# A change to a kernel

A Trainium2 kernel in raw Bass. Each change is traced through the code before it is run; then its result is given, and at the end why.

## The inputs

From the reference program:

~~~python
D_MODEL = 1024
BATCH = 1
SEQ = 256
DEPTH = 2
N_MIXERS = 2
N_A_LAYERS = (DEPTH + 1) // 2
N_B_LAYERS = DEPTH // 2
D_FF = ((8 * D_MODEL // 3 + 127) // 128) * 128
CHUNK = 128
A_DIM = 2 * D_MODEL
A_HEADS = 8
A_HEAD_DIM = A_DIM // A_HEADS
POOL_WINDOWS = (2, 4, 8, 16)
B_GROUPS = len(POOL_WINDOWS)
B_DIM = D_MODEL
B_GROUP_DIM = B_DIM // B_GROUPS
EPS = 1e-6
_first_inputs = first_inputs
_narrow_inputs = first_inputs
DEPTH_2 = 1
MLA_HEADS = 8
MLA_Q_RANK = 256
MLA_KV_RANK = 128
MLA_NOPE = 64
MLA_ROPE = 32
MLA_V = 64
ROPE_THETA = 10000.0
DSA_HEADS = 8
DSA_KV_HEADS = 2
DSA_HEAD_DIM = 64
IDX_HEADS = 8
IDX_DIM = 32
IDX_TOPK_MAX = 256
N_EXPERTS = 32
TOP_K = 4
D_EXPERT = D_MODEL
SWIGLU_ALPHA = 1.702
SWIGLU_LIMIT = 7.0
NORM_EPS = 1e-6
NEG_INF = -1e30
Q_BLOCK = 128
MOE_BLOCK = 128
MIX_WIDTH = MLA_HEADS * MLA_V + DSA_HEADS * DSA_HEAD_DIM
IN_WIDTH = sum(IN_SPLITS)
DEPTH_3 = 1
CHUNK_3 = 64
SB_HEAD_DIM = 64
SB_HEADS = D_MODEL // 128
SSM_WIDTH = D_MODEL // 2
def setup_inputs(seed=0):
    out = dict(first_inputs(seed))
    for name, value in second_inputs(seed + 1).items():
        if name != "x":
            out[name + "_2"] = value
    for name, value in third_inputs(seed + 2).items():
        if name != "x":
            out[name + "_3"] = value
    return out
def setup_inputs(seed=0):
    import zlib
    import numpy as np
    out = dict(_drawn_inputs(seed))
    spreads = {}
    factors = {'b_ada_2': 7.181,
     'g_pre_mix_2': 8.0,
     'g_post_mix_2': 8.0,
     'g_pre_ffn_2': 8.0,
     'g_post_ffn_2': 24.262,
     'g_q_a_2': 8.0,
     'g_kv_a_2': 8.0,
     'w_q_b_2': 4.879,
     'b_router_2': 8.0,
     'b_mlp1_2': 27.789,
     'b_mlp2_2': 64.0,
     'norm_mix_pre_3': 2.737,
     'norm_mix_post_3': 3.339,
     'b_gate_3': 26.876,
     'ssm_a_re_3': 64.0,
     'ssm_a_im_3': 44.136,
     'ssm_log_dt_3': 53.48,
     'ssm_b_re_3': 64.0,
     'ssm_b_im_3': 64.0,
     'ssm_c_re_3': 64.0,
     'ssm_c_im_3': 63.392,
     'ssm_b_glu_3': 39.221,
     'norm_xa_pre_3': 3.504,
     'norm_xa_post_3': 3.411,
     'norm_ffn_post_3': 3.904,
     'ffn_conv_b_3': 8.0}
    for name, (base, spread) in spreads.items():
        noise = np.random.default_rng([zlib.crc32(name.encode()), seed]).standard_normal(out[name].shape)
        drawn = base * np.exp(spread * noise) if base else spread * noise
        out[name] = jnp.asarray(drawn.astype(out[name].dtype))
    for name, factor in factors.items():
        out[name] = (out[name] * factor).astype(out[name].dtype)
    return out
~~~

## The kernel

This version passes the check below. Parts that the changes do not touch are left out, as marked.

~~~python
import math
from contextlib import ExitStack
import numpy as np
import concourse.bass as bass
from concourse import mybir
F32 = mybir.dt.float32
F32R = mybir.dt.float32r
I32 = mybir.dt.int32
U32 = mybir.dt.uint32
ALU = mybir.AluOpType
ACT = mybir.ActivationFunctionType
AX = mybir.AxisListType
P = 128
S = 256
D = 1024
DT = D // P
# ... lines 17 to 20 left out
HIGHS = 4
# ... lines 22 to 27 left out
    def __init__(self, nc, name, primed=0):
        self.sem, self.base = nc.alloc_semaphore(name), primed
    def __call__(self, n):
        return self.sem, self.base + n
    def done(self, n):
        self.base += n
class Steps:
    def __init__(self, nc, name, primed=0):
        self.sem, self.n, self.shift, self.eng = nc.alloc_semaphore(name), primed, 0, None
    def link(self, instruction):
        self.n += 1
        instruction.then_inc(self.sem, 1)
        self.eng.wait_ge(self.sem, self.n + self.shift)
    def loop(self, i, per):
        self.shift, self.at = i * per, self.n
# ... lines 43 to 51 left out
    def __init__(self, nc, memory, parts):
        self.memory, self.parts = memory, parts
        self.loaded = [nc.alloc_semaphore(f"slot{i}_loaded") for i in range(SLOTS)]
        self.used = [nc.alloc_semaphore(f"slot{i}_used") for i in range(SLOTS)]
        self.fills = [0] * SLOTS
        self.uses = [0] * SLOTS
        self.last = [None] * SLOTS
        self.next, self.limit = 0, SLOTS
    def slot(self, s):
        return self.memory[:, s * SLOT:(s + 1) * SLOT]
    def part(self, s):
        return self.parts[:, s * SLOT:(s + 1) * SLOT]
    def take(self, trips=1):
        s = self.next
        self.next = (s + 1) % self.limit
        fill = self.fills[s]
        self.fills[s] += trips
        return s, fill, self.last[s]
    def freed_by_use(self, s, trips=1):
        n = self.uses[s]
        self.uses[s] += trips
        self.last[s] = (self.used[s], n + trips)
        return n
    def freed_by(self, s, semaphore, value):
        self.last[s] = (semaphore, value)
    def vacant(self, eng, unit):
        if unit[2] is not None:
            eng.wait_ge(*unit[2])
# ... lines 80 to 82 left out
    def __init__(self, nc):
        self.ps = [nc.alloc_psum_tensor(f"bank{i}", [P, 512], F32) for i in range(8)]
        self.full = [nc.alloc_semaphore(f"bank{i}_full") for i in range(8)]
        self.free = [nc.alloc_semaphore(f"bank{i}_free") for i in range(8)]
        self.fulls = [0] * 8
        self.frees = [0] * 8
    def take(self, b, trips=1, signals=True):
        at = b, self.frees[b], self.fulls[b]
        self.frees[b] += trips
        if signals:
            self.fulls[b] += trips
        return at
    def vacant(self, eng, at):
        eng.wait_ge(self.free[at[0]], at[1] + 1)
    def ready(self, eng, at):
        eng.wait_ge(self.full[at[0]], at[2] + 1)
    def read(self, eng, at):
        eng.wait_ge(self.free[at[0]], at[1] + 2)
# ... lines 101 to 106 left out
        self.ring = Ring(nc, nc.alloc_sbuf_tensor("weight_slots", shape, F32), parts_view(nc, "weight_parts", shape))
# ... lines 108 to 110 left out
        self.banks = Banks(nc)
        self.ps = self.banks.ps
# ... lines 113 to 116 left out
        self.ones = self.const("ones", P)
# ... lines 118 to 121 left out
        self.squares, self.squares_added = Signal(nc, "squares_written"), Signal(nc, "squares_added")
        self.taps, self.last_taps = Signal(nc, "taps_added"), Signal(nc, "last_taps_written")
        self.operand, self.rstd_written = Signal(nc, "operand_written"), Signal(nc, "rstd_written")
        self.rstd = nc.alloc_sbuf_tensor("late_rstd", [P, S + TB], F32)
        self.hidden, self.gelus = Signal(nc, "hidden_written"), Signal(nc, "gelu_written")
        self.weights = Signal(nc, "attention_weights_written")
# ... lines 128 to 130 left out
        self.scaled = Signal(nc, "operand_scaled")
        self.vsteps = Steps(nc, "vector_steps")
# ... lines 133 to 135 left out
    def col(self, name):
        return self.const(name, 1)
    def param(self, name, t=0, n=1):
        at = self.param_at[name] + t
        return self.params[:, bass.ds(at, n)]
def constant_table():
    at, parts = {}, []
    def add(name, a):
        at[name] = sum(p.shape[1] for p in parts)
        parts.append(np.broadcast_to(np.asarray(a, np.float32), (P, np.shape(a)[-1])))
# ... lines 146 to 169 left out
    def add(name, ap, pattern="(r p) -> r p"):
        rows.append((name, ap.rearrange(pattern, p=P)))
# ... lines 172 to 187 left out
def transpose_tokens(K, pe, src, banks, width=DT):
    nc = K.nc
    for j, at in enumerate(banks):
# ... lines 191 to 197 left out
def rmsnorm(K, src, dst, gain, tiles, shift=None, add_to=None, loads=None, modulation=None):
    nc = K.nc
    bank = K.banks.take(6)
# ... lines 201 to 259 left out
class LateNorm:
    def __init__(self, K, gain, bank=0, rows=False):
        self.K, self.gain, self.rows, self.at = K, gain, rows, K.banks.take(bank)
        self.width = S + TB * rows
    def square(self, act, squares):
        self.squares = squares
# ... lines 266 to 269 left out
        K, v = self.K, self.K.nc.vector
# ... lines 271 to 275 left out
        K, v = self.K, self.K.nc.vector
# ... lines 277 to 282 left out
    def await_operand(self, eng, tiles=DT):
        eng.wait_ge(*self.K.operand((tiles + 1) // 2))
    def sum_squares(self, pe, squares):
        K, b = self.K, self.at[0]
# ... lines 287 to 296 left out
        K, b = self.K, self.at[0]
# ... lines 298 to 300 left out
    def invert(self, dve):
        K = self.K
        K.banks.read(dve, self.at)
        K.nc.vector.reciprocal(K.rstd[:, 0:self.width], K.rstd[:, 0:self.width]).then_inc(K.rstd_written.sem, 1)
        dve.wait_ge(*K.rstd_written(1))
    def done(self):
        self.K.squares.done(4)
        self.K.squares_added.done(1)
        self.K.operand.done(4)
        self.K.rstd_written.done(1)
# ... lines 311 to 322 stand in the diff
        self.units, self.uses = [], []
        for u in range(tiles // 2):
            self.units.append(self.ring.take())
            self.uses.append(self.ring.freed_by_use(self.units[-1][0]))
    def issue(self, sp):
# ... lines 328 to 330 left out
        for u, unit in enumerate(self.units):
            self.ring.vacant(sp, unit)
            sp.dma_start(self.ring.slot(unit[0]).rearrange("p (t n) -> p t n", t=2), self.view[:, 2 * u:2 * u + 2, :])\
                .then_inc(self.ring.loaded[unit[0]], 16)
def dense_down(K, src, weights, finish, following=None, norm=None, part=None):
# ... lines 336 to 351 stand in the diff
        def _(sp):
            weights.issue(sp)
            if part is not None:
                part.load(sp, range(4))
            if following is not None:
# ... lines 357 to 375 stand in the diff
                if u == 1 and norm is not None and part is not None:
# ... lines 377 to 382 stand in the diff
                norm.square(act, squares)
            for u in range(1, count):
                if u > HIGHS:
                    act.wait_ge(ring.used[units[u - HIGHS][0]], uses[u - HIGHS] + 1)
                ring.arrived(act, units[u])
                write_high(K, high_place(K, (u - 1) % HIGHS), ring.slot(units[u][0]))
                if u == 1:
                    if norm is not None:
                        norm.await_operand(act)
                    write_high(K, high, src[:, 2:, :])
                    if norm is not None:
# ... lines 394 to 399 stand in the diff
            if norm is not None:
                norm.write_operand(dve)
                norm.add_squares(dve, squares)
            for u in range(1, count):
                slot = units[u][0]
                leave_low(K, dve, K.high_written(max(1, u + (u > 1))), ring.slot(slot), high_place(K, (u - 1) % HIGHS),
                          ring.part(slot))
                if u == 1:
                    leave_low(K, dve, K.high_written(2), src[:, 2:, :], high, low[:, :, :])
                    if norm is not None:
# ... lines 410 to 421 stand in the diff
            m = K.nc.tensor.matmul(K.ps[c // 2][:, (c % 2) * S:(c % 2 + 1) * S],
                                   slot[:, kk * D + c * P:kk * D + (c + 1) * P], moving(kk),
# ... lines 424 to 451 stand in the diff
    K.nc.scalar.activation(high, source, ACT.Copy).then_inc(K.high_written.sem, 1)
def leave_low(K, dve, count, place, high, low):
    dve.wait_ge(*count)
    K.nc.vector.tensor_tensor(low, place, high.bitcast(F32), ALU.subtract)\
        .then_inc(K.low_written.sem, 1)
def flat(x):
    return x.rearrange("p t s -> p (t s)")
def multiply_parts(K, out, stationary, moving, start, stop, **flags):
    parts = ((0, 0), (0, 1), (1, 0))
    for n, (a, b) in enumerate(parts):
        m = K.nc.tensor.matmul(out, stationary[a], moving[b], start=start and n == 0, stop=stop and n == 2, **flags)
    return m
class UpWeights:
    def __init__(self, K, weights, tiles=DT):
        self.ring, self.weights, self.width = K.ring, weights, tiles * 256
        self.units, self.issued = [K.ring.take() for _ in weights[:K.ring.limit]], False
# ... lines 468 to 474 left out
        unit = self.units[n]
# ... lines 476 to 478 left out
def dense_up(K, src, tiles, jobs, ahead_weights, norm, squares, beside=None, part=None):
    nc, ring, banks = K.nc, K.ring, K.banks
    ahead = 2
    width = tiles * 256
    units, out = ahead_weights.units, []
    first = len(units)
# ... lines 485 to 570 left out
def up_unit(K, src, slot, tiles, ps, by_token=False):
# ... lines 572 to 579 left out
def up_unit_by_parts(K, src, weights, tiles, ps, by_token=False):
# ... lines 581 to 591 left out
    def __init__(self, K, w_in):
        self.ring, self.view, self.issued = K.ring, w_in.rearrange("(t p) n -> p t n", p=P), False
        trips = (FF // 256 - 1) // 2
        self.units = [[K.ring.take(n) for _ in range(2)] for n in (1, trips, trips)]
# ... lines 596 to 602 left out
        for pair, units in enumerate(self.units):
# ... lines 604 to 606 left out
def feed_forward(K, ahead, w_out, middle, finish, norm, following=None, part=None):
    nc, ring, banks = K.nc, K.ring, K.banks
    pairs = FF // 256
    trips = (pairs - 1) // 2
    w_out_v = w_out.rearrange("(t p) n -> p t n", p=P)
    up_units, load_up = ahead.units, ahead.load
    def banks_of(units, first_bank, trips=1):
        at = []
        for unit, b in zip(units, (first_bank, first_bank + 1)):
# ... lines 616 to 622 left out
    down_trips = (pairs - 3) // HIGHS
    first_down, first_uses = [], []
    for _ in range(pairs - HIGHS * down_trips):
        first_down.append(ring.take())
        first_uses.append(ring.freed_by_use(first_down[-1][0]))
    loop_down, loop_uses = [], []
    for _ in range(HIGHS):
# ... lines 630 to 639 stand in the diff
        hid = stack.enter_context(nc.sbuf_tensor("hidden", shape, F32, allow_name_mangling=True))
        hid_low = parts_view(nc, f"hidden_low{K.vsteps.n}", shape)
# ... lines 642 to 646 left out
        squares = hid[:, FF // P - DT:, :]
# ... lines 648 to 656 left out
        def _(sp):
# ... lines 658 to 663 left out
            with sp.Fori(1, trips) as i:
                for b, (units, at) in enumerate(loop_up):
                    for g, (unit, bank) in enumerate(zip(units, at)):
                        column = sp.snap(i * 512 + ((1 + b) * 256 + g * FF))
                        sp.wait_ge(banks.full[bank[0]], i + bank[2])
# ... lines 669 to 672 left out
            if part is not None:
                last_up = loop_up[1][1][1]
                sp.wait_ge(banks.full[last_up[0]], last_up[2] + trips)
                part.load(sp, (2, 3))
            for i in range(1, down_trips):
                for u, (unit, uses) in enumerate(zip(loop_down, loop_uses)):
                    sp.wait_ge(ring.used[unit[0]], uses + i)
# ... lines 680 to 683 left out
        def _(pe):
            def up_parts(i, unit, bank, place, n):
                pe.wait_ge(*nth(K.low_written, i, 4, n))
# ... lines 687 to 699 stand in the diff
            first_unit(K, pe, ring.slot(gate[0]), K.ps[gate_bank[0]], norm, squares).then_inc(banks.full[gate_bank[0]], 1)
            up_parts(0, up, up_bank, 3, 2)
            if part is not None:
                part.turn(pe)
            with pe.Fori(0, trips) as i:
# ... lines 705 to 719 stand in the diff
                loaded(act, i, unit)
                write_high(K, high_place(K, place), ring.slot(unit[0]))
# ... lines 722 to 728 left out
            with act.Fori(0, trips) as i:
                for b, (units, at) in enumerate(loop_up):
                    for g in range(2):
                        bank = (at if b == 0 else first_up[1])[g]
                        act.wait_ge(banks.full[bank[0]], i + (bank[2] + b))
                        split(i, units[g], 2 * b + g)
                    middle.act(act, i, b, (first_up[1], loop_up[0][1])[b])
            for u, unit in enumerate(first_down):
                bank, n = (loop_up[0][1][1], trips) if u == 0 else (first_up[1][u - 1], trips + 1)
                act.wait_ge(banks.full[bank[0]], bank[2] + n)
# ... lines 739 to 741 left out
            with act.Fori(0, down_trips) as i:
                for u, (unit, uses) in enumerate(zip(loop_down, loop_uses)):
                    if u:
# ... lines 745 to 750 stand in the diff
            def split(i, per, n, unit, place):
                leave_low(K, dve, nth(K.high_written, i, per, n), ring.slot(unit[0]), high_place(K, place),
# ... lines 753 to 772 left out
            for u, unit in enumerate(first_down):
                split(0, 0, before_down + 1 + u, unit, 1 + u)
                if u == 0:
                    middle.dve(dve, trips, pairs - 1, 0, first_up[1])
                    middle.finish(dve, pairs - 1, 0, hid, hid_high, hid_low)
# ... lines 778 to 789 stand in the diff
    K.nc.vector.tensor_tensor(low[:, tiles, :], hid[:, tiles, :], high[:, tiles, :].bitcast(F32),
                              ALU.subtract).then_inc(K.hidden.sem, 1)
class SiluGate:
    links, between = 2, False
    def __init__(self, K, buffer):
        self.K, self.buf = K, buffer
    def act(self, act, i, b, at):
        K, (gate, gate_free, _) = self.K, at[0]
        act.wait_ge(K.banks.free[gate], i + (gate_free + 2))
        part = self.buf[:, b, 0:2, :]
        K.nc.scalar.activation(part, part, ACT.Silu).then_inc(K.gelus.sem, 1)
    def dve(self, dve, i, pair, b, at):
        K, banks, ((gate, _, gate_full), (up, _, up_full)) = self.K, self.K.banks, at
        dve.wait_ge(banks.full[gate], i + (gate_full + 1))
        scaled(K, self.buf[:, b, 0:2, :], K.ps[gate]).then_inc(banks.free[gate], 1)
        dve.wait_ge(banks.full[up], i + (up_full + 1))
        scaled(K, self.buf[:, b, 2:4, :], K.ps[up]).then_inc(banks.free[up], 1)
        dve.wait_ge(banks.free[up], i + (at[1][1] + 2))
    def finish(self, dve, pair, b, hid, high, low):
        K = self.K
        dve.wait_ge(K.gelus.sem, pair + (K.gelus.base + 1))
        K.vsteps.link(K.nc.vector.tensor_tensor(hid[:, bass.ds(pair * 2, 2), :], self.buf[:, b, 0:2, :], self.buf[:, b, 2:4, :],
                                                ALU.mult))
        split_hidden(K, pair, hid, high, low)
# ... lines 814 to 820 stand in the diff
    def __init__(self, K, buffer, scaled_pair):
        self.K, self.buf, self.scaled = K, buffer, scaled_pair
# ... lines 823 to 826 left out
    def act(self, act, i, b, at):
        K, nc, (up, up_free, _) = self.K, self.K.nc, at[1]
        pair = act.snap(i * 2 + b) if not isinstance(i, int) else i * 2 + b
        act.wait_ge(K.banks.free[up], i + (up_free + 2))
        for n, tile in enumerate(self.tiles(act, pair)):
            m = nc.scalar.activation(self.buf[:, b, n, :], self.scaled[:, n, :], ACT.Identity, bias=K.param("ffn_conv_b", tile),
                                     scale=K.param("conv_w", tile + 2 * 2 * FF // P))
        m.then_inc(K.last_taps.sem, 1)
        act.wait_ge(K.taps.sem, i * 2 + (K.taps.base + b + 1))
        part = self.buf[:, b, 0:2, :]
        nc.scalar.activation(part, part, ACT.Gelu_apprx_tanh).then_inc(K.gelus.sem, 1)
    def dve(self, dve, i, pair, b, at):
        K, banks, ((gate, _, gate_full), (up, _, up_full)) = self.K, self.K.banks, at
# ... lines 840 to 844 left out
        K, v = self.K, self.K.nc.vector
# ... lines 846 to 864 left out
        split_hidden(K, pair, hid, high, low)
# ... lines 866 to 876 stand in the diff
    total = sum(r.shape[0] for _, r in rows)
    groups = -(-total // P)
    K.params = nc.alloc_sbuf_tensor("params", [P, groups * P], F32)
    K.param_at, at, pieces = {}, 0, []
    for name, r in rows:
        K.param_at[name] = at
        done = 0
# ... lines 884 to 892 left out
    with nc.sbuf_tensor([P, groups, P], F32) as raw, nc.sbuf_tensor([P, TB, D], F32) as tokens, nc.Block() as block:
# ... lines 894 to 941 left out
    nc, banks = K.nc, K.banks
    at = [banks.take(j) for j in range(4)]
# ... lines 944 to 968 left out
def spatial_gate(K, a, ahead, following, begun, begins):
    nc, banks = K.nc, K.banks
# ... lines 971 to 975 left out
    with nc.sbuf_tensor([P, tiles, S], F32) as u, nc.sbuf_tensor([P, TB, wide], F32) as v, \
# ... lines 977 to 979 left out
            def write(ps):
                for b in range(TB):
                    m = nc.scalar.activation(v[:, b, j * 256:(j + 1) * 256], ps[:, b * 256:(b + 1) * 256], ACT.Gelu_apprx_tanh,
                                             scale=K.rstd[:, S + b:S + b + 1])
                return m
# ... lines 985 to 996 left out
        w_out = DownWeights(K, a["a_w_out"][0], tiles)
        following = following()
        mix_at = [banks.take(0), banks.take(1)]
        gate_at = [banks.take(2 + h % 6) for h in range(heads)]
        with nc.sbuf_tensor([P, heads, P], F32) as raw, nc.sbuf_tensor([P, heads, P], F32) as bias, \
# ... lines 1002 to 1034 left out
            def _(dve):
# ... lines 1036 to 1046 left out
                m.then_inc(K.scaled.sem, 1)
                dve.wait_ge(bias_in, 16)
                for h, at in enumerate(gate_at):
# ... lines 1050 to 1057 left out
                    banks.read(dve, at)
                    nc.vector.tensor_tensor(u[:, 2 * h:2 * h + 2, :], u[:, 2 * h:2 * h + 2, :], gated[:, h % 2, :, :],
# ... lines 1060 to 1073 stand in the diff
        with nc.sbuf_tensor([P, DT, S], F32) as even, nc.sbuf_tensor([P, DT, S], F32) as odd, \
                nc.sbuf_tensor([P, 4, 2, 256], F32) as w, nc.Block() as block:
# ... lines 1076 to 1080 left out
            def _(dve):
                K.vsteps.eng = dve
                link = K.vsteps.link
                src = p
                for g, window in enumerate(windows):
# ... lines 1086 to 1093 left out
                    nc.vector.tensor_tensor(mean, mean, p[:, first:first + 2, :], ALU.subtract)\
                        .then_inc(K.scaled.sem, 1)
# ... lines 1096 to 1103 left out
            def _(pe):
                pe.wait_ge(grp_in, 16)
                for g, at in enumerate(group_at):
                    pe.wait_ge(*K.scaled(g + 1))
                    banks.vacant(pe, at)
                    pooled = (even, odd)[g % 2]
                    for half in range(2):
                        for k in range(2):
                            m = nc.tensor.matmul(K.ps[at[0]][:, half * S:(half + 1) * S],
                                                 w[:, g, k, half * P:(half + 1) * P], pooled[:, 2 * g + k, :],
# ... lines 1114 to 1120 stand in the diff
    GROUPS, PAIRS, BANK = 6, DT // 2, 7
    def __init__(self, K, a):
        nc = K.nc
        self.K, self.view = K, a["w_ada_2"][0].rearrange("(t p) n -> p t n", p=P)
        self.columns = nc.alloc_sbuf_tensor("mod_columns", [P, self.GROUPS * DT], F32)
        K.gain1, K.gain2, K.gate1, K.gate2 = (nc.alloc_sbuf_tensor(n, [P, DT], F32) for n in
                                              ("gain_mix", "gain_ffn", "gate_mix", "gate_ffn"))
        K.shift1, K.shift2 = self.columns[:, 0:DT], self.columns[:, 3 * DT:4 * DT]
        self.loaded = [nc.alloc_semaphore(f"modulation_loaded{n}") for n in range(self.PAIRS)]
        self.condition_written, self.condition_repeated = (nc.alloc_semaphore("condition_" + n) for n in ("written", "repeated"))
        self.rows_at, self.turned_at = [None] * self.GROUPS, [None] * self.GROUPS
    def take_buffers(self, stack):
        def buffer(name, *shape):
            return stack.enter_context(self.K.nc.sbuf_tensor(name, [P, *shape], F32))
        self.slot = buffer("modulation_slot", 2 * D)
# ... lines 1136 to 1139 left out
    def __init__(self, M, begun, begins):
        self.M, self.begun, self.begins = M, begun, begins
# ... lines 1142 to 1147 left out
    def use(self, places):
        self.places = [place.rearrange("p (t n) -> p t n", t=2) for place in (self.M.slot[:, :], *places)]
        return self
# ... lines 1151 to 1158 left out
        K, at = M.K, M.rows_at[g]
# ... lines 1160 to 1172 left out
        K = M.K
# ... lines 1174 to 1182 left out
        K = M.K
# ... lines 1184 to 1190 left out
        K, v = M.K, M.K.nc.vector
# ... lines 1192 to 1209 left out
def attention(K, qb, heads, keys, scores, weights, values, halves, out, order=range(8),
              loads=None):
    nc, banks = K.nc, K.banks
# ... lines 1213 to 1281 left out
    def __init__(self, scale, bias=None, slopes=None, distance=None):
        self.scale, self.bias, self.slopes, self.distance = scale, bias, slopes, distance
    def begin(self, K, qb, heads, keys, w, at):
        self.K, self.qb, self.heads, self.keys, self.w, self.at = K, qb, heads, keys, w, at
# ... lines 1286 to 1292 left out
        K, nc = self.K, self.K.nc
# ... lines 1294 to 1300 left out
        K, nc, w, keys = self.K, self.K.nc, self.w, self.keys
# ... lines 1302 to 1342 left out
class MixedWeights:
# ... lines 1344 to 1359 left out
    def issue(self, sp):
        a = self.a
        view = a["w_in_2"][0].rearrange("(t p) n -> p t n", p=P)
        for i in range(2):
            sp.dma_start(self.w_in[:, 4 * i:4 * i + 4, :], view[:, 4 * i:4 * i + 4, :]).then_inc(self.w_in_loaded[i], 16)
        sp.dma_start(self.w_q, a["w_q_b_2"][0].rearrange("(t p) n -> p t n", p=P)).then_inc(self.w_q_loaded, 16)
        sp.dma_start(self.w_kv, a["w_kv_b_2"][0].rearrange("(t p) n -> p t n", p=P)).then_inc(self.w_kv_loaded, 16)
def mixed_attention(K, a, W):
# ... lines 1368 to 1370 left out
    T = MixedTables()
    with nc.sbuf_tensor("mixed", [P, DT, S], F32) as T.mix:
        with ExitStack() as stack:
            def buffer(name, *shape):
                return stack.enter_context(nc.sbuf_tensor(name, [P, *shape], F32))
# ... lines 1376 to 1379 left out
                   K.h[:, :, :], buffer("sparse_weights_late", heads, S)]
            T.room = buffer("index_parts", TB * heads * S)
# ... lines 1382 to 1389 stand in the diff
    nc, banks, ps = K.nc, K.banks, K.ps
    heads, scratch = 8, K.spare
    w_in, w_q, w_kv = W.w_in, W.w_q, W.w_kv
# ... lines 1393 to 1398 left out
    def part(at, *shape):
        size = math.prod(shape)
        room = scratch[:, at:at + size]
# ... lines 1402 to 1409 left out
        def buffer(name, *shape, dt=F32):
            return stack.enter_context(nc.sbuf_tensor(name, [P, *shape], dt))
# ... lines 1412 to 1694 left out
        def done(n, b):
            return sum(len(score_banks[m]) for m in range(n)) + b + 1
# ... lines 1697 to 1832 left out
        def buffer(name, *shape, dt=F32):
            return stack.enter_context(nc.sbuf_tensor(name, list(shape), dt))
# ... lines 1835 to 1999 left out
        def buffer(name, *shape, dt=F32):
            return stack.enter_context(nc.sbuf_tensor(name, list(shape), dt))
# ... lines 2002 to 2011 left out
    def __init__(self, nc, tokens, number, rank, gate, expert, first, b1, sum):
        self.loaded = [nc.alloc_semaphore(f"expert_slot{s}_loaded") for s in range(EXPERT_SLOTS)]
        self.tokens, self.number, self.rank, self.gate = tokens, number, rank, gate
        self.expert, self.first, self.b1, self.sum = expert, first, b1, sum
# ... lines 2016 to 2049 left out
        def buffer(name, *shape, dt=F32):
            return stack.enter_context(nc.sbuf_tensor(name, [P, *shape], dt))
# ... lines 2052 to 2289 left out
        def buffer(name, *shape, dt=F32):
            return stack.enter_context(nc.sbuf_tensor("s5_" + name, list(shape), dt))
# ... lines 2292 to 2337 left out
    def vector(self, dve, i):
        if i == 1:
            self.phase_and_decay(dve)
        elif i == 2:
            self.input_factors(dve)
        elif 3 <= i <= 6:
            self.read_turned(dve, i - 3)
        elif 7 <= i <= 10:
            self.write_angles(dve, i - 7)
# ... lines 2347 to 2362 left out
    def scalar(self, act):
        act.wait_ge(self.angles, 1)
        self.K.nc.scalar.activation(self.small["half"], self.phase[:, :], ACT.Sin, scale=0.5)
        self.K.nc.scalar.activation(self.small["sin"], self.phase[:, :], ACT.Sin).then_inc(self.sines, 1)
# ... lines 2367 to 2486 left out
def two_branches(K, a, T, memory, k_mem, v_mem, ahead):
    nc = K.nc
    with ExitStack() as stack:
        def buffer(name, *shape):
            return stack.enter_context(nc.sbuf_tensor(name, [P, *shape], F32))
# ... lines 2492 to 2500 left out
            def write(ps):
                for b in range(TB):
                    m = nc.scalar.activation(v[:, b, j * 256:(j + 1) * 256], ps[:, b * 256:(b + 1) * 256], ACT.Copy,
                                             scale=K.rstd[:, S + b:S + b + 1])
                return m
# ... lines 2506 to 2528 left out
        gates = [memory.turned_rows[:, :, :], early[:, 4 * S:12 * S].rearrange("p (t s) -> p t s", s=S)]
# ... lines 2530 to 2541 stand in the diff
    def __init__(self, K):
        self.K, self.units = K, []
    def add(self, weights, src, tiles, by_token=False):
        K = self.K
        n = len(self.units)
        K.ring.next = n % self.SLOTS
        unit, at = K.ring.take(), K.banks.take(self.BANKS[n % 2])
        K.ring.freed_by(unit[0], K.banks.full[at[0]], at[2] + 1)
        self.units.append((weights, src, tiles, by_token, unit, at))
        return at
    def load(self, sp):
        K = self.K
        for weights, _, tiles, _, unit, _ in self.units:
            K.ring.vacant(sp, unit)
            sp.dma_start(K.ring.slot(unit[0])[:, 0:tiles * 256].rearrange("p (t n) -> p t n", n=256),
                         weights.rearrange("(t p) n -> p t n", p=P)).then_inc(K.ring.loaded[unit[0]], 16)
# ... lines 2558 to 2563 left out
def branches(K, a, T, q, k, v, u, o, y, cos, tables, mem, k_mem, v_mem, gates):
# ... lines 2565 to 2602 left out
    with nc.Block() as block:
# ... lines 2604 to 2786 left out
        def _(dve):
# ... lines 2788 to 2853 left out
            V.tensor_copy(K.sums[:, 0:1], K.ones[:, 0:1]).then_inc(y_sums, 1)
# ... lines 2855 to 2870 left out
def cross_attention(K, a, w_out, k, v, later):
    nc = K.nc
    heads = 4
# ... lines 2874 to 2885 stand in the diff
            attention(K, qb, heads, S, lambda h: [(q[:, 2 * h + i, tokens], k[:, 2 * h + i, :]) for i in range(2)],
# ... lines 2887 to 2894 stand in the diff
    w_in, w_out = a["ffn_w_in"], a["ffn_w_out"]
    ahead = []
# ... lines 2897 to 2937 left out
~~~

## The check

Each version is built for the chip and then run in the instruction-level simulator with its race detector on. The run must end, and the outputs must be finite and agree with the reference within bounds. A version can fail by a data race, a semaphore race, a deadlock, NaN or inf, wrong values, a read of memory that it has not written, or a refusal by the build. The simulator fills memory that was never written with NaN and refuses most reads of bytes that still belong to an earlier tile.

## Change 1, to the kernel above

~~~diff
--- before.py
+++ after.py
@@ -311,12 +311,102 @@
 def scaled(K, out, ps):
     return K.nc.vector.tensor_tensor(out, ps[:, :].rearrange("p (t s) -> p t s", t=2),
                                      K.rstd[:, 0:S].unsqueeze(1).broadcast_to([P, 2, S]), ALU.mult)
-def take_accumulators(K, signals=True):
-    return [K.banks.take(b, signals=signals and b == 3) for b in range(4)]
-def read_accumulators(K, dve, out, finish):
-    K.vsteps.eng = dve
-    for j, (b, _, _) in enumerate(out):
-        finish(dve, j, K.ps[b]).then_inc(K.banks.free[b], 1)
+class Accumulators:
+    def __init__(self, K, last, uses, trips=1):
+        self.K, self.trips = K, trips
+        self.at = [K.banks.take(b, signals=False) for b in range(4)]
+        for b in range(3):
+            K.banks.fulls[b] += trips
+        self.ended = [(K.banks.full[b], self.at[b][2] + trips) for b in range(3)] + [(K.ring.used[last[0]], uses + trips)]
+    def vacant(self, pe):
+        for at in self.at:
+            self.K.banks.vacant(pe, at)
+    def ready(self, eng, b):
+        eng.wait_ge(*self.ended[b])
+class Residual:
+    def __init__(self, K, scale=None):
+        self.K, self.scale = K, scale
+    def plan(self):
+        pass
+    def tensor(self, pe, squares):
+        pass
+    def scalar(self, act, out, squares):
+        pass
+    def write(self, b):
+        ps, x = self.K.ps[b], flat(self.K.x[:, 2 * b:2 * b + 2, :])
+        if self.scale is None:
+            return self.K.nc.vector.tensor_tensor(x, ps[:, :], x, ALU.add)
+        return self.K.nc.vector.scalar_tensor_tensor(x, ps[:, :], self.scale, x, ALU.mult, ALU.add)
+    def vector(self, dve, out, squares):
+        for b in range(4):
+            out.ready(dve, b)
+            self.write(b).then_inc(self.K.banks.free[b], 1)
+    def done(self):
+        pass
+class Stored(Residual):
+    def __init__(self, K, dst, by_norm=False):
+        self.K, self.dst, self.by_norm = K, dst, by_norm
+    def write(self, b):
+        dst, ps = self.dst[:, 2 * b:2 * b + 2, :], self.K.ps[b]
+        return scaled(self.K, dst, ps) if self.by_norm else self.K.nc.vector.tensor_copy(flat(dst), ps[:, :])
+class Gated(Residual):
+    def __init__(self, K, dst, gates):
+        self.K, self.dst, self.gates = K, dst, gates
+    def write(self, b):
+        v = self.K.nc.vector
+        out, part = (flat(x[:, 2 * b:2 * b + 2, :]) for x in (self.dst, self.gates))
+        self.K.vsteps.link(v.tensor_tensor(part, self.K.ps[b][:, :], part, ALU.mult))
+        return v.tensor_tensor(out, out, part, ALU.add)
+class PostNorm(Residual):
+    def __init__(self, K, gain):
+        self.K, self.gain = K, gain
+    def plan(self):
+        self.at = self.K.banks.take(6)
+    def tensor(self, pe, squares):
+        K = self.K
+        K.banks.vacant(pe, self.at)
+        pe.wait_ge(*K.squares_added(1))
+        for t in range(2):
+            K.nc.tensor.matmul(K.ps[6][:, 0:S], K.ones, squares[:, t, :], start=t == 0, stop=False)
+        pe.wait_ge(*K.squares(4))
+        for t in (6, 7):
+            m = K.nc.tensor.matmul(K.ps[6][:, 0:S], K.ones, squares[:, t, :], start=False, stop=t == 7)
+        m.then_inc(K.banks.full[6], 1)
+    def scalar(self, act, out, squares):
+        K = self.K
+        for b in range(4):
+            out.ready(act, b)
+            K.nc.scalar.activation(flat(squares[:, 2 * b:2 * b + 2, :]), K.ps[b][:, :], ACT.Square).then_inc(K.squares.sem, 1)
+        K.banks.ready(act, self.at)
+        K.nc.scalar.activation(K.rstd[:, 0:S], K.ps[6][:, 0:S], ACT.Sqrt, bias=K.col("eps"), scale=1.0 / D)\
+            .then_inc(K.banks.free[6], 1)
+    def vector(self, dve, out, squares):
+        K, v, link = self.K, self.K.nc.vector, self.K.vsteps.link
+        K.vsteps.eng = dve
+        def chunk(b):
+            return squares[:, 2 * b:2 * b + 2, :]
+        dve.wait_ge(*K.squares(2))
+        link(v.tensor_tensor(chunk(0), chunk(0), chunk(1), ALU.add))
+        dve.wait_ge(*K.squares(3))
+        v.tensor_tensor(chunk(0), chunk(0), chunk(2), ALU.add).then_inc(K.squares_added.sem, 1)
+        K.banks.read(dve, self.at)
+        link(v.reciprocal(K.rstd[:, 0:S], K.rstd[:, 0:S]))
+        def normed(b):
+            for t in (2 * b, 2 * b + 1):
+                m = v.scalar_tensor_tensor(squares[:, t, :], K.ps[b][:, t % 2 * S:(t % 2 + 1) * S], self.gain(t), K.rstd[:, 0:S],
+                                           ALU.mult, ALU.mult)
+            m.then_inc(K.banks.free[b], 1)
+        def add(b):
+            K.banks.read(dve, out.at[b])
+            v.tensor_tensor(K.x[:, 2 * b:2 * b + 2, :], K.x[:, 2 * b:2 * b + 2, :], chunk(b), ALU.add)
+        normed(0)
+        for b in range(1, 4):
+            normed(b)
+            add(b - 1)
+        add(3)
+    def done(self):
+        self.K.squares.done(4)
+        self.K.squares_added.done(1)
 class DownWeights:
     def __init__(self, K, weights, tiles):
         self.ring, self.tiles, self.view, self.issued = K.ring, tiles, weights.rearrange("(t p) n -> p t n", p=P), False
@@ -336,16 +426,18 @@
     nc, ring, banks = K.nc, K.ring, K.banks
     tiles, units, uses = weights.tiles, weights.units, weights.uses
     count = len(units)
-    out = take_accumulators(K, signals=False)
+    out = Accumulators(K, units[-1], uses[-1])
     if part is not None:
         part.plan_first()
         part.plan_last()
+    finish.plan()
     with ExitStack() as stack:
         def buffer():
             return stack.enter_context(nc.sbuf_tensor("source_part", [P, tiles - 2, S], F32R, allow_name_mangling=True))
         low = buffer()
         high = K.h_high[:, 0:tiles - 2, :] if tiles - 2 <= DT else buffer()[:, :, :]
-        if norm is not None:
+        squares = None
+        if norm is not None or type(finish) is PostNorm:
             squares = stack.enter_context(nc.sbuf_tensor("late_squares", [P, DT, S], F32, allow_name_mangling=True))
         block = stack.enter_context(nc.Block())
         @block.sync
@@ -357,19 +449,18 @@
                 following.issue(sp)
         @block.tensor
         def _(pe):
-            for at in out:
-                banks.vacant(pe, at)
+            out.vacant(pe)
             for u, unit in enumerate(units):
                 if u == 0:
                     ring.arrived(pe, unit)
                     if norm is not None:
                         norm.await_operand(pe, 2)
-                    m = down_unit(K, ring.slot(unit[0]), lambda kk: src[:, kk, :], True, count == 1)
+                    m = down_unit(K, ring.slot(unit[0]), lambda kk: src[:, kk, :], True, False)
                 else:
                     pe.wait_ge(*K.low_written(max(2, u + 1)))
                     m = down_unit_by_parts(K, (high_place(K, (u - 1) % HIGHS), ring.part(unit[0])),
                                            lambda kk: (high[:, 2 * u - 2 + kk, :], low[:, 2 * u - 2 + kk, :]),
-                                           False, u == count - 1)
+                                           False, u == count - 1, banks.full if u == count - 1 else None)
                 m.then_inc(ring.used[unit[0]], 1)
                 if u == 0 and norm is not None:
                     norm.sum_squares(pe, squares)
@@ -377,6 +468,7 @@
                     part.turn(pe)
             if part is not None:
                 part.multiply(pe)
+            finish.tensor(pe, squares)
         @block.scalar
         def _(act):
             if norm is not None:
@@ -394,6 +486,7 @@
                         norm.root(act)
                         if part is not None:
                             part.read_rows(act)
+            finish.scalar(act, out, squares)
         @block.vector
         def _(dve):
             K.vsteps.eng = dve
@@ -410,12 +503,12 @@
                         norm.invert(dve)
                         if part is not None:
                             part.write_columns(dve)
-            dve.wait_ge(ring.used[units[-1][0]], uses[-1] + 1)
-            read_accumulators(K, dve, out, finish)
+            finish.vector(dve, out, squares)
     for signal in (K.high_written, K.low_written):
         signal.done(count if count > 1 else 0)
     if norm is not None:
         norm.done()
+    finish.done()
 def down_unit(K, slot, moving, first, last):
     for kk in range(2):
         for c in range(DT):
@@ -424,28 +517,16 @@
                                    start=first and kk == 0 and c % 2 == 0, stop=last and kk == 1,
                                    skip_group_check=True)
     return m
-def down_unit_by_parts(K, weights, moving, first, last):
-    for kk in range(2):
-        for c in range(DT):
-            m = multiply_parts(K, K.ps[c // 2][:, (c % 2) * S:(c % 2 + 1) * S],
-                               [w[:, kk * D + c * P:kk * D + (c + 1) * P] for w in weights], moving(kk),
-                               first and kk == 0 and c % 2 == 0, last and kk == 1, skip_group_check=True)
+def down_unit_by_parts(K, weights, moving, first, last, full=None):
+    for b in range(4):
+        for kk in range(2):
+            for c in (2 * b, 2 * b + 1):
+                m = multiply_parts(K, K.ps[b][:, (c % 2) * S:(c % 2 + 1) * S],
+                                   [w[:, kk * D + c * P:kk * D + (c + 1) * P] for w in weights], moving(kk),
+                                   first and kk == 0 and c % 2 == 0, last and kk == 1, skip_group_check=True)
+        if full is not None and b < 3:
+            m.then_inc(full[b], 1)
     return m
-def add_residual(K, scale=None):
-    def finish(dve, j, ps):
-        x = K.x[:, 2 * j:2 * j + 2, :].rearrange("p t s -> p (t s)")
-        if scale is None:
-            return K.nc.vector.tensor_tensor(x, ps[:, :], x, ALU.add)
-        return K.nc.vector.scalar_tensor_tensor(x, ps[:, :], scale, x, ALU.mult, ALU.add)
-    return finish
-def store_scaled_to(K, dst):
-    def finish(dve, j, ps):
-        return scaled(K, dst[:, 2 * j:2 * j + 2, :], ps)
-    return finish
-def store_to(K, dst):
-    def finish(dve, j, ps):
-        return K.nc.vector.tensor_copy(dst[:, 2 * j:2 * j + 2, :].rearrange("p t s -> p (t s)"), ps[:, :])
-    return finish
 def high_place(K, n):
     return K.ring.part(SLOTS + n)
 def write_high(K, high, source):
@@ -630,10 +711,11 @@
         loop_down.append(ring.take(down_trips))
         loop_uses.append(ring.freed_by_use(loop_down[-1][0], down_trips))
     peeled = len(first_down)
-    out = take_accumulators(K, signals=False)
+    out = Accumulators(K, loop_down[-1], loop_uses[-1], down_trips)
     before_down = 2 * pairs
     if part is not None:
         part.plan_last()
+    finish.plan()
     next_weights = None if following is None else following()
     shape = [P, FF // P, S]
     with ExitStack() as stack:
@@ -687,13 +769,13 @@
                 pe.wait_ge(banks.free[bank[0]], i + (bank[1] + 1))
                 up_unit_by_parts(K, (K.h_high, h_low), (high_place(K, place), ring.part(unit[0])), DT, K.ps[bank[0]])\
                     .then_inc(banks.full[bank[0]], 1)
-            def down(i, u, unit, place, first=False, last=False):
+            def down(i, u, unit, place, first=False, full=None):
                 pe.wait_ge(*nth(K.hidden, i, HIGHS, u + 1))
                 pe.wait_ge(*nth(K.low_written, i, HIGHS, before_down + u + 1))
                 tile = [bass.ds(i * (2 * HIGHS) + (2 * u + kk), 1) for kk in range(2)]
                 down_unit_by_parts(K, (high_place(K, place), ring.part(unit[0])),
                                    lambda kk: (hid_high[:, tile[kk], :], hid_low[:, tile[kk], :]),
-                                   first, last).then_inc(ring.used[unit[0]], 1)
+                                   first, False, full).then_inc(ring.used[unit[0]], 1)
             (gate, up), (gate_bank, up_bank) = first_up
             ring.arrived(pe, gate)
             banks.vacant(pe, gate_bank)
@@ -705,15 +787,15 @@
                 for b, (units, at) in enumerate(loop_up):
                     for g in range(2):
                         up_parts(i, units[g], at[g], 2 * b + g, 3 + 2 * b + g)
-            for at in out:
-                banks.vacant(pe, at)
+            out.vacant(pe)
             for u, unit in enumerate(first_down):
                 down(0, u, unit, 1 + u, first=u == 0)
             with pe.Fori(0, down_trips) as i:
                 for u, unit in enumerate(loop_down):
-                    down(i, peeled + u, unit, u)
+                    down(i, peeled + u, unit, u, full=banks.full if u == HIGHS - 1 else None)
             if part is not None:
                 part.multiply(pe)
+            finish.tensor(pe, squares)
         @block.scalar
         def _(act):
             def split(i, unit, place):
@@ -745,6 +827,7 @@
                         act.wait_ge(ring.used[first_down[u - 1][0]], first_uses[u - 1] + 1)
                     act.wait_ge(ring.used[unit[0]], i + uses)
                     split(i, unit, u)
+            finish.scalar(act, out, squares)
         @block.vector
         def _(dve):
             K.vsteps.eng = dve
@@ -778,12 +861,12 @@
             with dve.Fori(0, down_trips) as i:
                 for u, unit in enumerate(loop_down):
                     split(i, HIGHS, before_down + 1 + peeled + u, unit, u)
-            dve.wait_ge(ring.used[loop_down[-1][0]], loop_uses[-1] + down_trips)
-            read_accumulators(K, dve, out, finish)
+            finish.vector(dve, out, squares)
     for signal in (K.high_written, K.low_written):
         signal.done(before_down + pairs)
     K.hidden.done(pairs)
     norm.done()
+    finish.done()
 def split_hidden(K, pair, hid, high, low):
     tiles = bass.ds(pair * 2, 2)
     K.vsteps.link(K.nc.vector.tensor_copy(high[:, tiles, :], hid[:, tiles, :]))
@@ -814,7 +897,7 @@
 def swiglu(K, ahead, w_out, norm_at, following=None, part=None):
     norm = LateNorm(K, lambda t: K.param("ffn_norm", norm_at + t))
     with K.nc.sbuf_tensor([P, 2, 4, S], F32) as gated:
-        feed_forward(K, ahead, w_out, SiluGate(K, gated), add_residual(K, 0.5), norm, following, part)
+        feed_forward(K, ahead, w_out, SiluGate(K, gated), Residual(K, 0.5), norm, following, part)
     K.gelus.done(FF // 256)
 class ConvGate:
     links, between = 5, True
@@ -866,11 +949,11 @@
 def conv_feed_forward(K, a, ahead):
     norm = LateNorm(K, lambda t: K.param("norm_ffn_pre", t))
     with K.nc.sbuf_tensor([P, 2, 4, S], F32) as conv, K.nc.sbuf_tensor([P, 4, S], F32) as scaled_pair:
-        feed_forward(K, ahead, a["ffn_w_down_3"][0], ConvGate(K, conv, scaled_pair), store_to(K, K.h), norm)
+        feed_forward(K, ahead, a["ffn_w_down_3"][0], ConvGate(K, conv, scaled_pair),
+                     PostNorm(K, lambda t: K.param("norm_ffn_post", t)), norm)
     K.gelus.done(FF // 256)
     K.taps.done(FF // 256)
     K.last_taps.done(FF // 256)
-    rmsnorm(K, K.h[:, :, :], None, lambda t: K.param("norm_ffn_post", t), DT, add_to=K.x[:, :, :])
 def setup(K, a, const, first):
     nc, banks = K.nc, K.banks
     rows = parameter_rows(a)
@@ -1060,14 +1143,14 @@
                                             ALU.mult)
         K.squares.done(1)
         K.scaled.done(1)
-        dense_down(K, u, w_out, add_residual(K), following, part=begins.use([flat(K.h[:, :, :]), v[:, 0, :], v[:, 1, :]]))
+        dense_down(K, u, w_out, Residual(K), following, part=begins.use([flat(K.h[:, :, :]), v[:, 0, :], v[:, 1, :]]))
 def pool_mixer(K, a, w_in, later, begun, begins):
     nc, banks = K.nc, K.banks
     windows = (2, 4, 8, 16)
     with nc.sbuf_tensor([P, DT, S], F32) as p, nc.sbuf_tensor([P, DT, S], F32) as y, nc.sbuf_tensor([P, DT * S], F32) as room:
         w_out = DownWeights(K, a["b_w_out"][0], DT)
         following = later()
-        dense_down(K, K.h, w_in, store_scaled_to(K, p), norm=LateNorm(K, lambda t: K.param("mix_norm", DT + t), bank=6),
+        dense_down(K, K.h, w_in, Stored(K, p, by_norm=True), norm=LateNorm(K, lambda t: K.param("mix_norm", DT + t), bank=6),
                    part=begun)
         grp_in = nc.alloc_semaphore("group_weights_loaded")
         group_at = [banks.take(g) for g in range(4)]
@@ -1114,7 +1197,7 @@
                                                  start=k == 0, stop=k == 1)
                     m.then_inc(banks.full[at[0]], 1)
         K.scaled.done(4)
-        dense_down(K, y, w_out, add_residual(K), following,
+        dense_down(K, y, w_out, Residual(K), following,
                    part=begins.use([flat(K.h[:, :, :]), flat(p[:, :, :]), room[:, :]]))
     return following
 class Modulations:
@@ -1382,8 +1465,7 @@
             mixed_inputs(K, a, W, T)
             w_o = DownWeights(K, a["w_o_2"][0], DT)
             mixed_heads(K, T, w_o)
-        dense_down(K, T.mix, w_o, store_to(K, K.h))
-    rmsnorm(K, K.h[:, :, :], None, lambda t: K.gate1[:, t:t + 1], DT, add_to=K.x[:, :, :])
+        dense_down(K, T.mix, w_o, PostNorm(K, lambda t: K.gate1[:, t:t + 1]))
 class MixedTables:
     pass
 def mixed_inputs(K, a, W, T):
@@ -2530,12 +2612,7 @@
         y = early[:, 0:4 * S].rearrange("p (t s) -> p t s", s=S)
         branches(K, a, T, q, k, v, u, o, y, cos, tables, memory.turned_rows, k_mem, v_mem, gates)
         w_ssm, w_out = DownWeights(K, a["w_branch_ssm_3"][0], 4), DownWeights(K, a["w_out_3"][0], DT)
-        def finish(dve, j, ps):
-            part = flat(gates[1][:, 2 * j:2 * j + 2, :])
-            out = flat(K.h[:, 2 * j:2 * j + 2, :])
-            K.vsteps.link(nc.vector.tensor_tensor(part, ps[:, :], part, ALU.mult))
-            return nc.vector.tensor_tensor(out, out, part, ALU.add)
-        dense_down(K, y, w_ssm, finish, w_out)
+        dense_down(K, y, w_ssm, Gated(K, K.h, gates[1]), w_out)
     return w_out
 class Native:
     SLOTS, BANKS = 3, (6, 7)
@@ -2874,12 +2951,11 @@
     with ExitStack() as stack:
         def buffer(name, *shape):
             return stack.enter_context(nc.sbuf_tensor(name, [P, *shape], F32))
-        mixed, q = buffer("branches_mixed", DT, S), buffer("cross_q", DT, S)
+        q = buffer("cross_q", DT, S)
         w_q = DownWeights(K, a["xa_wq_3"][0], DT)
-        dense_down(K, K.h, w_out, store_to(K, mixed), w_q)
-        rmsnorm(K, mixed[:, :, :], None, lambda t: K.param("norm_mix_post", t), DT, add_to=K.x[:, :, :])
+        dense_down(K, K.h, w_out, PostNorm(K, lambda t: K.param("norm_mix_post", t)), w_q)
         w_o = DownWeights(K, a["xa_wo_3"][0], DT)
-        dense_down(K, K.h, w_q, store_scaled_to(K, q), w_o, LateNorm(K, lambda t: K.param("norm_xa_pre", t), bank=7))
+        dense_down(K, K.h, w_q, Stored(K, q, by_norm=True), w_o, LateNorm(K, lambda t: K.param("norm_xa_pre", t), bank=7))
         following = later()
         for qb in range(TB):
             tokens = slice(qb * P, (qb + 1) * P)
@@ -2887,8 +2963,7 @@
                       Softmax(256 ** -0.5), lambda h, kb, half: v[:, kb, h * 256 + half * P:h * 256 + (half + 1) * P], 2,
                       lambda ps: [(K.h[:, 4 * i:4 * i + 4, tokens], ps[i][:, :].rearrange("p (t q) -> p t q", t=4))
                                   for i in range(2)])
-        dense_down(K, K.h, w_o, store_to(K, q))
-        rmsnorm(K, q[:, :, :], None, lambda t: K.param("norm_xa_post", t), DT, add_to=K.x[:, :, :], loads=following.issue)
+        dense_down(K, K.h, w_o, PostNorm(K, lambda t: K.param("norm_xa_post", t)), following)
     return following
 def transformer_blocks(nc, a, const, const_at, out):
     K = Kit(nc, const_at, const.shape[1])
~~~

### Trace

1. Hunks in order.
- `take_accumulators`/`read_accumulators` become `Accumulators` (PSUM banks 0..3, `full[0..2]`, and `ring.used` for bank 3). New finishers are `Residual`, `Stored`, `Gated` and `PostNorm` (bank 6, `K.squares`, `K.squares_added`, `K.rstd`, `squares`).
- `dense_down`: `finish.plan/tensor/scalar/vector/done`, a `late_squares` buffer for `PostNorm`, and `full` increments in the last unit.
- `down_unit_by_parts`: bank becomes the outer loop and `full[b]` is signalled for b<3. The old closures are removed.
- `feed_forward`: the same hooks, `full` increments on u == HIGHS-1 of each trip, and `norm.done(); finish.done()` after the block.
- `swiglu` takes `Residual(K, 0.5)`. `conv_feed_forward` takes `PostNorm` and drops `rmsnorm`.
- Spatial gate, pool mixer, mixed attention, two branches and cross attention are changed to the new finishers. `mixed` is removed, and the last cross projection gets `following`.

2. Do the bank counts agree in `dense_down`? `take(b, signals=False)` adds 1 to `frees[b]` and leaves `fulls[b]`; the constructor then adds trips=1 for b<3. `ended[b]` is `at[2] + 1`. The last unit issues `m.then_inc(full[b], 1)` once each for b=0,1,2. Bank 3 waits for `ring.used` at uses+1, which the last matmul of bank 3 raises. The unit counts are 8 (16 tiles), 4 (8 tiles) and 2 (4 tiles), so the last unit is never the u == 0 unit that lacks `full`. These counts agree.

3. Do they agree in `feed_forward`? FF = ((2730+127)//128)*128 = 2816, so there are 22 tiles and pairs = 11, up trips = 5, down_trips = (11-3)//4 = 2, and peeled = 11-8 = 3. Trip 0 raises `full[b]` to at+1 and trip 1 to at+2; `ended[b]` asks at+2. Bank 3 asks loop uses+2. Only the last trip satisfies the wait.

4. Does the new loop order break accumulation? For bank 0 of the first unit, kk=0: c=0 has start=True on n == 0, c=1 has start=False, and kk=1 has no start. One `first_mm` per bank comes first. The Trainium skill's PSUM page says that it clears the bits of the whole bank in the quadrants written, so c=1 then overwrites on clear bits and later products add. The order within a bank is sound.

5. Bank sharing while the PE goes on: DVE or ACT reads bank 0 after `full[0]`, while the PE writes banks 1..3. These are different banks. In `PostNorm`, ACT squares all four banks before the root; DVE's `normed` comes after `banks.read(dve, self.at)`, which follows the Sqrt on ACT. Thus ACT and DVE do not read one bank together if the waits inside hold.

6. `PostNorm` with `norm=None` (mixed attention, two places in cross attention). Let the base of `K.squares` be B. ACT raises B+1..B+4. DVE waits B+2, adds chunk 1 into chunk 0 and links; waits B+3, adds chunk 2 and raises `squares_added` to A+1. The PE waits A+1, multiplies tiles 0,1, waits B+4, multiplies tiles 6,7 and raises `full[6]`. ACT takes the root and raises `free[6]` to at+2. DVE inverts with a link, and `normed(b)` overwrites squares after the PE's reads. `add(b)` waits for `free[b]` at at+2, raised once by `normed(b)`. `done` adds 4 and 1. This use closes.

7. `PostNorm` beside a `LateNorm`: `conv_feed_forward` passes both. What do the shared signals hold at that point? `LateNorm.done` reads `self.K.squares.done(4)` and `self.K.squares_added.done(1)`, so the early norm of this block contributes four increments of `K.squares` and one of `K.squares_added`. The bodies that issue them are left out, but the base accounting fixes their number. `norm.done()` stands after the block and before `finish.done()`; both follow the emission of every wait. `Signal.__call__` returns `self.base + n`, with no shift for the early norm.

8. With B and A the bases on entry, the early norm brings `K.squares` to B+4 and `K.squares_added` to A+1 at the start of the feed forward, since its rstd scales the gates. At the tail:
- DVE: `dve.wait_ge(*K.squares(2))` asks B+2 and passes at once.
- DVE: `K.squares(3)` asks B+3 and passes at once.
- PE: `K.squares_added(1)` asks A+1 and passes at once. `K.squares(4)` asks B+4 and passes too.
Real tail values would be B+5..B+8 and A+2.

9. Does any other line order DVE after ACT's tail squares? DVE's preceding work is `split(i, HIGHS, before_down + 1 + peeled + u, ...)`, which waits for `high_written`, from ACT's high parts before `finish.scalar`. `PostNorm.vector` holds no `out.ready`. So after the last split DVE goes straight to `tensor_tensor(chunk(0), chunk(0), chunk(1))` on `squares = hid[:, FF // P - DT:, :]`, tiles 14..21. ACT writes those tiles only after `out.ready(act, 0)`, which needs the last down unit on the PE, and that unit needs DVE's last low part. DVE's read and write of tiles 14..17 and ACT's Square into them therefore have no ordering.

10. The PE is in the same position. After its last down unit it passes `vacant` on bank 6 (no tail increment of `free[6]` is due) and the two stale waits, then reads tiles 14, 15, 20, 21 while ACT writes squares there. The suspicion is confirmed as missing ordering. The bytes are not unwritten: `hid` tiles were written by `finish` of the gates, so NaN from fresh memory is not what is met.

11. Could this be a semaphore race instead? The increments of `K.squares` come from ACT in order, and those that meet B+2 are all from the early norm, settled long before. The wait is met deterministically, only too early. Conflicting accesses are what show.

12. Remaining places. `Residual` in `swiglu` and the mixers uses no squares signal, so `LateNorm` beside it is harmless. `Stored(by_norm=True)` reads rstd after `norm.invert`, which comes earlier on DVE with a wait. `Gated` links before its add, and `K.vsteps.eng` is set at the head of the DVE function. `scalar_tensor_tensor` takes one PSUM tensor, a [P,1] SBUF scalar and an SBUF tensor, all from partition 0, which is legal.

13. Space: `late_squares` is 8 KiB in `dense_down`, beside 6 KiB of source part; cross attention loses 8 KiB of `mixed`, and the feed forward reuses `hid`. `following` in the last cross projection is issued after `weights.issue(sp)` and goes through the ring's vacancy waits, whose values come from slots already planned. No cycle shows.

14. Weighing: the earlier `PostNorm` users close. The last feed forward puts early-norm and tail-norm waits on the same numbers, so DVE, PE and ACT meet unordered on `hid` tiles 14..21. That happens on every schedule, and the race detector should report it before any value comparison. The forecast is a data race.

Verdict before the run: it fails with a data race (chance of passing: 4 in 100).

### Result

The version failed with a data race.

~~~text
RaceCondition: Single-core race (core 0)
WRITE(hidden_15483) without proper synchronization with prior op READ(hidden_low377_15484) which is PE instruction #14150, but this WRITE is only synchronized with PE instructions through #14109.
Prior Instruction I-16081 :  PE Matmult out=[dt.float32@bank3_set+256:[[512, 128], [1, 256]]] in=[dt.float32r@hidden_low377_15484_set:R[PE_tmp_16030][[5632, 128], [1, 256]], dt.float32r@weight_parts_49_set+17280:[[24576, 128], [1, 128]]] start_tensor_calc=False stop_tensor_calc=False tile_size=(128, 128) tile_position=(0, 0) 
Current Instruction I-16863 : DVE TensorTensor wait:S[squares_written]>=65 out=[dt.float32@hidden_15483_set+3584:[[5632, 128], [1, 512]]] in=[dt.float32@hidden_15483_set+3584:[[5632, 128], [1, 512]], dt.float32@hidden_15483_set+4096:[[5632, 128], [1, 512]]] op=AluOpType.add  update:S[vector_steps]++1
~~~

## Trying a fix

Steps 8 and 9 found this. DVE's `squares_written` >= 65 is `K.squares(2)`, B+2, already met by the early norm. Offset 3584 is tile 14; PE #14150 still reads aliased `hidden_low`. The repair must offset all four tail waits.

~~~diff
--- before.py
+++ after.py
@@ -327,5 +327,5 @@
     def __init__(self, K, scale=None):
         self.K, self.scale = K, scale
-    def plan(self):
+    def plan(self, norm):
         pass
     def tensor(self, pe, squares):
@@ -361,13 +361,14 @@
     def __init__(self, K, gain):
         self.K, self.gain = K, gain
-    def plan(self):
+    def plan(self, norm):
         self.at = self.K.banks.take(6)
+        self.before = 0 if norm is None else 1
     def tensor(self, pe, squares):
         K = self.K
         K.banks.vacant(pe, self.at)
-        pe.wait_ge(*K.squares_added(1))
+        pe.wait_ge(*K.squares_added(self.before + 1))
         for t in range(2):
             K.nc.tensor.matmul(K.ps[6][:, 0:S], K.ones, squares[:, t, :], start=t == 0, stop=False)
-        pe.wait_ge(*K.squares(4))
+        pe.wait_ge(*K.squares(4 * self.before + 4))
         for t in (6, 7):
             m = K.nc.tensor.matmul(K.ps[6][:, 0:S], K.ones, squares[:, t, :], start=False, stop=t == 7)
@@ -386,7 +387,7 @@
         def chunk(b):
             return squares[:, 2 * b:2 * b + 2, :]
-        dve.wait_ge(*K.squares(2))
+        dve.wait_ge(*K.squares(4 * self.before + 2))
         link(v.tensor_tensor(chunk(0), chunk(0), chunk(1), ALU.add))
-        dve.wait_ge(*K.squares(3))
+        dve.wait_ge(*K.squares(4 * self.before + 3))
         v.tensor_tensor(chunk(0), chunk(0), chunk(2), ALU.add).then_inc(K.squares_added.sem, 1)
         K.banks.read(dve, self.at)
@@ -431,5 +432,5 @@
         part.plan_first()
         part.plan_last()
-    finish.plan()
+    finish.plan(norm)
     with ExitStack() as stack:
         def buffer():
@@ -716,5 +717,5 @@
     if part is not None:
         part.plan_last()
-    finish.plan()
+    finish.plan(norm)
     next_weights = None if following is None else following()
     shape = [P, FF // P, S]
~~~

With a `LateNorm` present, the tail waits ask B+6, B+7, B+8 and A+2, so DVE follows ACT's squares, and ACT follows the last down unit through `full[b]`. While banks 1 to 3 finish, only tiles 20 and 21 are still read, and chunk 3 waits for bank 3. Without a norm nothing changes, and the two `done` calls total 8 and 2. The remaining risk is a left-out count in the early norm or a fault hidden behind this race; neither looks likely. Chance of passing: 87 in 100.

The patched version passed the check.

The pass confirms that waits raised by `4 * self.before` and `self.before` give the tail its order; the patched version was not run on a chip. The patch cures the fault and gives up no part of the change. The same `plan(norm)` covers `dense_down`, where no printed call pairs the two norms, so the run did not test that case. "Aliased" in the try rests on the left-out `parts_view`; the message only makes it likely.

## Why change 1 failed

The rule is from the code: a `wait_ge` for a value that the semaphore has already reached orders nothing that comes after that value. Before the change, DVE waited for the last down unit's `ring.used` before it read the accumulators, and `rmsnorm` ran after `norm.done()` had moved the base on.

On a chip the values can come out wrong: the engines run independently, so low parts may be overwritten before use and stale bytes summed.

The trace in hindsight. The forecast of a data race was right. Steps 7 to 9 decided it: one base for both norms, B+2 already met, and no `out.ready` in `PostNorm.vector`.

Step 9 names DVE against ACT and step 10 PE against ACT. The reported pair is another victim of the same early wait: DVE's write of tile 14 against PE's read of a low part. Step 10 says that the `hid` tiles were written by `finish` of the gates, but does not ask whether the low parts share those bytes and are still being read.

Step 7 rested on left-out increments; the pass of the patched version, which adds 4 and 1, supports its counts. The stale PE waits of steps 8 and 10 are corrected there too. The pass also shows that the buffers of step 13 fit, though not the separate sums.

To carry over. When a second user of a counting signal is added inside a block whose base advances only at the end, add the first user's increments to every new wait, or give the second user a semaphore of its own. Also check which engine still reads any view of the scratch bytes being reused.
